# A change to a kernel

A Trainium2 kernel in raw Bass. Each change is traced through the code before it is run; then its result is given, and at the end why.

## The inputs

From the reference program:

~~~python
D_MODEL = 1024
BATCH = 1
SEQ = 1024
DEPTH = 2
GRID_W = 64
CTX_LEN = 256
EPS = 1e-6
NEG_INF = -1e30
HEAD_DIM = 64
N_Q_HEADS = (D_MODEL // 2) // HEAD_DIM
N_KV_HEADS = N_Q_HEADS // 4
Q_GROUP = N_Q_HEADS // N_KV_HEADS
WINDOW = 128
BLOCK = 128
ROPE_BASE = 10000.0
ATT_WIDTH = N_Q_HEADS * HEAD_DIM
KV_WIDTH = N_KV_HEADS * HEAD_DIM
GM_WIDTH = D_MODEL // 2
GM_GROUPS = 8
GM_GROUP_DIM = GM_WIDTH // GM_GROUPS
CHUNK = 128
Q_END = ATT_WIDTH
KV_END = Q_END + 2 * KV_WIDTH
IN_WIDTH = KV_END + 2 * GM_WIDTH
MIX_WIDTH = ATT_WIDTH + GM_WIDTH
POOL_SIZES = (2, 4, 8, 16)
POOL_GROUPS = len(POOL_SIZES)
POOL_GROUP_DIM = D_MODEL // POOL_GROUPS
D_FF_DENSE = 256 * ((8 * D_MODEL // 3 + 255) // 256)
N_EXPERTS = 8
TOP_K = 2
D_FF_EXPERT = 7 * D_MODEL // 2
N_EVEN = (DEPTH + 1) // 2
N_ODD = DEPTH // 2
kernel_name = "hybrid_window_gmlp_pool_moe_dit"
_drawn_inputs = setup_inputs
def setup_inputs(seed: int = 0) -> dict:
    key = jax.random.key(seed)
    ks = jax.random.split(key, 24)
    D = D_MODEL
    f32 = jnp.float32
    nrm = lambda k, shp, s: jax.random.normal(k, shp, f32) * s
    return {
        "x": nrm(ks[0], (BATCH, SEQ, D), 1.0),
        "c": nrm(ks[1], (BATCH, D), 1.0),
        "ctx": nrm(ks[2], (BATCH, CTX_LEN, D), 1.0),
        "c_ctx": nrm(ks[3], (D,), 1.0),
        "w_ada": nrm(ks[4], (DEPTH, D, 6 * D), D ** -0.5),
        "b_ada": nrm(ks[5], (DEPTH, 6 * D), 0.02),
        "w_in": nrm(ks[6], (N_EVEN, D, IN_WIDTH), D ** -0.5),
        "attn_sink": nrm(ks[7], (N_EVEN, N_Q_HEADS), 1.0),
        "gm_gain": 1.0 + nrm(ks[8], (N_EVEN, GM_WIDTH), 0.1),
        "gm_w_s": nrm(ks[9], (N_EVEN, GM_GROUPS, CHUNK, CHUNK), CHUNK ** -0.5),
        "gm_b_s": 1.0 + nrm(ks[10], (N_EVEN, GM_GROUPS, CHUNK), 0.1),
        "w_out": nrm(ks[11], (N_EVEN, MIX_WIDTH, D), MIX_WIDTH ** -0.5),
        "ffn_w_gate": nrm(ks[12], (N_EVEN, D, D_FF_DENSE), D ** -0.5),
        "ffn_w_up": nrm(ks[13], (N_EVEN, D, D_FF_DENSE), D ** -0.5),
        "ffn_w_down": nrm(ks[14], (N_EVEN, D_FF_DENSE, D), D_FF_DENSE ** -0.5),
        "pool_w": nrm(ks[15], (N_ODD, POOL_GROUPS, POOL_GROUP_DIM, POOL_GROUP_DIM), POOL_GROUP_DIM ** -0.5),
        "pool_scale": 1.0 + nrm(ks[16], (N_ODD, D), 0.1),
        "router_w": nrm(ks[17], (N_ODD, D, N_EXPERTS), D ** -0.5),
        "moe_w_gate": nrm(ks[18], (N_ODD, N_EXPERTS, D, D_FF_EXPERT), D ** -0.5),
        "moe_w_up": nrm(ks[19], (N_ODD, N_EXPERTS, D, D_FF_EXPERT), D ** -0.5),
        "moe_w_down": nrm(ks[20], (N_ODD, N_EXPERTS, D_FF_EXPERT, D), D_FF_EXPERT ** -0.5),
        "final_gain": 1.0 + nrm(ks[21], (D,), 0.1),
    }
def setup_inputs(seed=0):
    import zlib
    import numpy as np
    out = dict(_drawn_inputs(seed))
    spreads = {}
    factors = {'attn_sink': 31.127}
    for name, (base, spread) in spreads.items():
        noise = np.random.default_rng([zlib.crc32(name.encode()), seed]).standard_normal(out[name].shape)
        drawn = base * np.exp(spread * noise) if base else spread * noise
        out[name] = __import__('jax').numpy.asarray(drawn.astype(out[name].dtype))
    for name, factor in factors.items():
        out[name] = (out[name] * factor).astype(out[name].dtype)
    return out
~~~

## The kernel

This version passes the check below. Parts that the changes do not touch are left out, as marked.

~~~python
from contextlib import ExitStack
import numpy as np
import concourse.bass as bass
from concourse import mybir
P = 128
D = 1024
SEQ = 1024
CTX_LEN = 256
DEPTH = 2
GRID_W = 64
EPS = 1e-6
NEG_INF = -1e30
# ... lines 13 to 31 left out
TC = CTX_LEN // P
CHUNK_FF = 256
FB = CHUNK_FF // P
TOKENS = 512
TILES_PASS = TOKENS // P
# ... lines 37 to 40 left out
WIDTHS = (128, 144, 160) + tuple(range(256, TOKENS + 1, ROUND))
MAX_PASSES = N_EXPERTS + (TOP_K * SEQ - N_EXPERTS) // TOKENS
# ... lines 43 to 45 left out
def constants():
# ... lines 47 to 63 left out
    tile = [slice(i * P, (i + 1) * P) for i in range(TX)]
# ... lines 65 to 71 left out
    out["half_starts"] = (np.arange(TOKENS // ROUND) * 2 * ROUND).astype(f)
# ... lines 73 to 80 left out
    def sem(name):
        used.append(nc.alloc_semaphore(f"{phase}_{name}"))
        return used[-1]
    ctx.callback(clear)
    return sem
def modulation_phase(nc, mod, dram, keep, first_load):
    F, R = mybir.dt.float32, mybir.dt.float32r
    ACT, ALU = mybir.ActivationFunctionType, mybir.AluOpType
    ctx = ExitStack()
    with ctx:
        def sb(n, s, d=F):
            return ctx.enter_context(nc.sbuf_tensor(f"mod_{n}", s, d))
# ... lines 93 to 97 left out
        sem = phase_semaphores(nc, ctx, "mod")
        WBUF = 3
        w_sb = [sb(f"w{i}", [P, KD, 512]) for i in range(WBUF)]
        b_sb = [sb(f"b{i}", [P, 512]) for i in range(WBUF)]
        x_sb = sb("x", [P, TX + TC, D])
        c_col = sb("c", [P, 2, KD])
        c_silu = keep["c_silu"]
        lhs_mixed = sb("lhs_mixed", [P, KD, P])
        wide = [sb(f"wide{i}", [P, 512]) for i in range(2)]
        square = sb("square", [P, D])
        sums = sb("sums", [P, TX + TC])
        eps = sb("eps", [P, 1])
# ... lines 110 to 115 stand in the diff
        small_ld, x_ld = sem("small_ld"), [sem(f"x_ld{i}") for i in range(3)]
        w_ld = [sem(f"w_ld{i}") for i in range(WBUF)]
        silu, lhs, wide_mm, wide_out, col_mm, col_out = (
# ... lines 119 to 124 stand in the diff
        @block.sync
        def _(sp):
            sp.dma_start(c_col[:, 0, :], mod["c"].rearrange("a (k p) -> p (a k)", p=P)).then_inc(small_ld, 16)
            sp.dma_start(c_col[:, 1, :], mod["c_ctx"].rearrange("(k p) -> p k", p=P)).then_inc(small_ld, 16)
            sp.dma_start(keep["ident"][:, :], dram["ident"]).then_inc(small_ld, 16)
            x_tiles = mod["x"].rearrange("a (t p) d -> p (a t) d", p=P)
            def load_w(n):
                s = slice(n * 512, (n + 1) * 512)
                sp.dma_start(w_sb[n % WBUF][:, :, :], mod["w_ada"][0, :, s].rearrange("(k p) f -> p k f", p=P))\
# ... lines 134 to 144 left out
        def _(pe):
# ... lines 146 to 157 left out
                if n >= 2:
                    pe.wait_ge(col_out, n - 1)
                for j in range(4):
                    last = pe.matmul(col_ps[n % 2][:, j, :], wide[n % 2][:, j * P:(j + 1) * P],
                                     keep["ident"][:, 0:65:64], start=True, stop=True)
                last.then_inc(col_mm, 1)
            def turn():
                i = 0
                for g, (first, tiles, _) in enumerate(GROUPS):
# ... lines 167 to 173 stand in the diff
                        last.then_inc(turned, 1)
                        i += 1
            pe.wait_ge(small_ld, 48)
            for n in range(CHUNKS):
                products(n)
                if n >= 1:
                    columns(n - 1)
            columns(CHUNKS - 1)
            turn()
        @block.scalar
        def _(act):
# ... lines 185 to 187 left out
            for g, (first, tiles, _) in enumerate(GROUPS):
                act.wait_ge(x_ld[g], 16)
                for t in range(first, first + tiles):
                    if t:
                        act.wait_ge(squared, t)
                    act.activation(square[:, :], x_sb[:, t, :], ACT.Square, accum_out=sums[:, t:t + 1]).then_inc(squared, 1)
                act.wait_ge(squared, first + tiles)
                act.activation(root[:, first:first + tiles], sums[:, first:first + tiles], ACT.Sqrt, scale=1.0 / D,
                               bias=eps[:, 0:1]).then_inc(rooted, 1)
            act.wait_ge(col_out, CHUNKS)
            i = 0
# ... lines 199 to 212 stand in the diff
        def _(dve):
            dve.memset(eps[:, :], EPS).then_inc(eps_ok, 1)
            dve.wait_ge(silu, 1)
            dve.tensor_copy(lhs_mixed[:, :, 0:P // 2], c_silu[:, 0, :].unsqueeze(2).to_broadcast([P, KD, P // 2]))
            dve.tensor_copy(lhs_mixed[:, :, P // 2:P], c_silu[:, 1, :].unsqueeze(2).to_broadcast([P, KD, P // 2]))\
               .then_inc(lhs, 1)
            def sums_of(n):
                dve.wait_ge(wide_mm, n + 1)
                if n >= 2:
                    dve.wait_ge(col_mm, n - 1)
                dve.tensor_tensor(wide[n % 2][:, :], wide_ps[n % 2][:, :], b_sb[n % WBUF][:, :], ALU.add).then_inc(wide_out, 1)
            def columns_of(n):
                dve.wait_ge(col_mm, n + 1)
                vec, half = n // 2, (n % 2) * 4
                dve.tensor_scalar(keep["attn_cols"][:, 1 - vec, half:half + 4], col_ps[n % 2][:, :, 0], float(vec), None, ALU.add)
                dve.tensor_scalar(keep["attn_cols"][:, 3 - vec, half:half + 4], col_ps[n % 2][:, :, 1], float(vec), None, ALU.add)\
# ... lines 229 to 233 left out
            def normalize(g):
                first, tiles, _ = GROUPS[g]
                dve.wait_ge(rooted, g + 1)
                dve.reciprocal(rstd[:, first:first + tiles], root[:, first:first + tiles]).then_inc(inverted, 1)
                dve.wait_ge(inverted, g + 1)
                for t in range(first, first + tiles):
                    dve.tensor_scalar(x_sb[:, t, :], x_sb[:, t, :], rstd[:, t:t + 1], None, ALU.mult).then_inc(normed, 1)
            chunk(0)
            chunk(1)
            normalize(0)
            for n in range(2, CHUNKS):
                chunk(n)
            normalize(1)
# ... lines 247 to 258 stand in the diff
    ACT, ALU = mybir.ActivationFunctionType, mybir.AluOpType
    ctx = ExitStack()
    with ctx:
        def sb(n, s, d=F):
            return ctx.enter_context(nc.sbuf_tensor(f"proj_{n}", s, d))
        def ps(n, s):
            bank = ctx.enter_context(nc.psum_tensor(f"proj_{n}_ps", [P, 512], F))
            if len(s) == 3:
                return bank[:, 0:s[1] * s[2]].rearrange("p (a b) -> p a b", a=s[1])
            return bank[:, 0:s[1]]
        sem = phase_semaphores(nc, ctx, "proj")
# ... lines 270 to 282 left out
        turn_ps = [ps(f"turn{i}", [P, 4, P]) for i in range(2)]
# ... lines 284 to 290 left out
        rounded, split, mm, turned, turned_out, ready, chain, squared = (
            sem(n) for n in ("rounded", "split", "mm", "turned", "turned_out", "ready", "chain", "squared"))
# ... lines 293 to 322 left out
        def _(pe):
            def turn(u):
# ... lines 325 to 330 left out
                for j in range(4):
                    last = pe.transpose(turn_ps[i % 2][:, j, :], roped[i % 2][:, j * P:(j + 1) * P].bitcast(F),
                                        keep["ident"][:, :])
                last.then_inc(turned, 1)
# ... lines 335 to 344 left out
            for u, (i, t) in enumerate(UNITS):
                pe.wait_ge(split, i + 1)
# ... lines 347 to 349 left out
                here = slice(t * P, (t + 1) * P)
                for k in range(KD):
                    wh, wl = w_hi[i % 2][:, k, :], w_lo[i % 2][:, k, :]
                    pe.matmul(bank[:, :], keep["x_hi"][:, k, here], wh, start=(k == 0), stop=False)
                    pe.matmul(bank[:, :], keep["x_hi"][:, k, here], wl, start=False, stop=False)
                    last = pe.matmul(bank[:, :], keep["x_lo"][:, k, here], wh, start=False, stop=(k == KD - 1))
# ... lines 356 to 362 left out
        def _(act):
            def round_piece(i):
# ... lines 365 to 370 left out
                act.activation(w_hi[i % 2][:, :, :], raw[i % 2][:, :, :], ACT.Copy).then_inc(rounded, 1)
            def copy_turned(u):
                i = turns.index(u)
                piece, t = PIECES[UNITS[u][0]], UNITS[u][1]
                act.wait_ge(turned, i + 1)
                if i == 0:
                    act.wait_ge(summed, SUMS)
                if piece == "kv" and t == 0:
                    act.wait_ge(vec_mm, PROJ_VECTORS)
                    act.activation(keep["vec_part"][:, :], vec_ps[0:VEC_ROWS, :], ACT.Copy).then_inc(vec_out, 1)
                if piece[0] == "q":
                    to = keep["q_parts"][:, 4 * int(piece[1]):4 * int(piece[1]) + 4, t * P:(t + 1) * P]
                    act.activation(to, turn_ps[i % 2][:, :, :], ACT.Copy, scale=float(HEAD) ** -0.5).then_inc(turned_out, 1)
                else:
                    act.activation(keep["k_parts"][:, :, t * P:(t + 1) * P], turn_ps[i % 2][:, :, :], ACT.Copy)\
# ... lines 386 to 408 left out
        def _(dve):
# ... lines 410 to 414 left out
            def rest(i):
                dve.wait_ge(rounded, i + 1)
                dve.tensor_tensor(w_lo[i % 2][:, :, :], raw[i % 2][:, :, :], w_hi[i % 2][:, :, :].bitcast(F), ALU.subtract)\
                   .then_inc(split, 1)
# ... lines 419 to 449 left out
            for u, (i, t) in enumerate(UNITS):
# ... lines 451 to 455 left out
                if who[u] != "dve":
                    continue
# ... lines 458 to 463 left out
                if n >= 2:
                    dve.wait_ge(turned, n - 1)
                if PIECES[i] != "kv":
                    rotate(u, t, 4)
                    whole = with_cos[:, :].rearrange("p (h f) -> p h f", h=4)
                    upper, lower = (roped[n % 2].rearrange("p (h s f) -> p h s f", h=4, s=2)[:, :, s, :] for s in range(2))
                    link(dve.tensor_copy(upper, whole))
                    dve.tensor_tensor(lower, whole, upper.bitcast(F), ALU.subtract).then_inc(ready, 1)
                    continue
# ... lines 473 to 477 left out
                whole = with_cos[:, 0:P].rearrange("p (h f) -> p h f", h=2)
                parts = roped[n % 2].rearrange("p (h s d f) -> p h s d f", h=2, s=2, d=2)
                for d in range(2):
                    last = dve.tensor_copy(parts[:, :, 0, d, :], whole)
                link(last)
                for d in range(2):
                    last = dve.tensor_tensor(parts[:, :, 1, d, :], whole, parts[:, :, 0, d, :].bitcast(F), ALU.subtract)
                last.then_inc(ready, 1)
        @block.gpsimd
        def _(pool):
# ... lines 488 to 490 left out
            for j in range(MOD_LOADS):
# ... lines 492 to 494 left out
                rows = slice(j % 2 * D // 2, (j % 2 + 1) * D // 2)
# ... lines 496 to 499 left out
def attention_phase(nc, sink, w_ada, b_ada, gm, dram, keep):
    F, R = mybir.dt.float32, mybir.dt.float32r
    ACT, ALU, AX = mybir.ActivationFunctionType, mybir.AluOpType, mybir.AxisListType
    ctx = ExitStack()
    with ctx:
        def sb(n, s, d=F):
            return ctx.enter_context(nc.sbuf_tensor(f"att_{n}", s, d))
        def ps(n, s):
            return ctx.enter_context(nc.psum_tensor(f"att_{n}_ps", s, F))
        sem = phase_semaphores(nc, ctx, "att")
# ... lines 510 to 513 left out
        def top_sb(n, s, d=F):
            return ctx.enter_context(nc.sbuf_tensor(f"att_{n}", s, d, side="right"))
# ... lines 516 to 531 left out
        turn_ps = ps("turn", [P, 1024])
        out_ps = [ps(f"out{i}", [P, 512]) for i in range(2)]
        ld, made, scored, chain, minus_ok, exp_ok = (sem(n) for n in ("ld", "made", "scored", "chain", "minus", "exp"))
        turned, copied, valued, scaled, inverse_ok, written = (
            sem(n) for n in ("turned", "copied", "valued", "scaled", "inverse_ok", "written"))
# ... lines 537 to 547 left out
        def _(sp):
            sp.dma_start(prob[0][:, 0:3 * P], dram["mask"]).then_inc(ld, 16)
            sp.dma_start(sinks[:, :], sink[0, :].partition_broadcast(P)).then_inc(ld, 16)
            def load_mod(j):
# ... lines 552 to 554 left out
                rows = slice(j % 2 * D // 2, (j % 2 + 1) * D // 2)
# ... lines 556 to 571 left out
            for b in range(W_OUT_BLOCKS):
                k = slice(b * W_OUT_ROWS, (b + 1) * W_OUT_ROWS)
# ... lines 574 to 577 left out
        def _(pe):
            def score(s):
# ... lines 580 to 592 left out
                blocks = slice(1 if first == n * P else 0, (last - first) // P, 2)
# ... lines 594 to 596 left out
            def turn(s):
# ... lines 598 to 602 left out
                for j in range((last - first + CTX) // P):
                    x = pe.transpose(turn_ps[:, FAR + j * P:FAR + (j + 1) * P], prob[s % PROBS][:, j * P:(j + 1) * P],
                                     keep["ident"][:, :])
                x.then_inc(turned, 1)
            def value(g, quarter):
# ... lines 608 to 610 left out
                cols = slice(side * HEAD, (side + 1) * HEAD)
# ... lines 612 to 615 left out
                tiles = [(j, TX + j) for j in range(TC)] + [(TC + j, first // P + j) for j in range((last - first) // P)]
                parts = [(odd, m) for odd in range(2) for m in range(len(tiles))]
                for odd, m in parts[quarter * len(parts) // 4:(quarter + 1) * len(parts) // 4]:
                    at, tile = tiles[m]
                    out = out_ps[g % 2][odd * HEAD:(odd + 1) * HEAD, 0:GROUP // 2 * P].rearrange("p (a q) -> p a q", q=P)
                    x = pe.matmul(out, keep["v"][:, tile, cols], prob_t[g % 2][:, at, odd:GROUP:2, :],
                                  start=(m == 0), stop=(m == len(tiles) - 1))
# ... lines 623 to 723 left out
        def _(act):
            act.wait_ge(ld, 32)
            act.activation(ident_r[:, :], keep["ident"][:, :], ACT.Copy).then_inc(made, 1)
            act.activation(mask_r[:, :], prob[0][:, 0:3 * P], ACT.Copy).then_inc(made, 1)
            act.wait_ge(v_made, 2)
            act.activation(v_root[:, :], v_sum[:, :], ACT.Sqrt, scale=1.0 / GM, bias=eps[:, 0:1]).then_inc(v_rooted, 1)
            def exps(s):
# ... lines 731 to 734 left out
                if s >= PROBS:
                    act.wait_ge(turned, s - PROBS + 1)
# ... lines 737 to 739 left out
            def copy_turned(s):
# ... lines 741 to 743 left out
                act.wait_ge(turned, s + 1)
                if g >= 2:
                    act.wait_ge(valued, g - 1)
                act.activation(prob_t[g % 2][:, 0:keys // P, h, :],
                               turn_ps[:, FAR:FAR + keys].rearrange("p (a q) -> p a q", q=P), ACT.Copy).then_inc(copied, 1)
# ... lines 749 to 754 left out
            for half in range(2):
                act.wait_ge(w_turned, half + 1)
                act.activation(keep["w_s_t"][:, 4 * half:4 * half + 4, :], w_s_ps[:, 4 * half:4 * half + 4, :], ACT.Copy)
# ... lines 758 to 764 left out
def mixer_output_phase(nc, gm, ffn_w, dram, keep):
    F, R = mybir.dt.float32, mybir.dt.float32r
    ACT, ALU = mybir.ActivationFunctionType, mybir.AluOpType
    ctx = ExitStack()
    with ctx:
        def sb(n, s, d=F):
            return ctx.enter_context(nc.sbuf_tensor(f"mix_{n}", s, d))
# ... lines 772 to 776 left out
        sem = phase_semaphores(nc, ctx, "mix")
# ... lines 778 to 782 left out
        first = ctx.enter_context(nc.sbuf_tensor("mix_first", [VEC_ROWS, 2, P], F, side="right"))
# ... lines 784 to 787 left out
        eps, ssum, sroot, srstd = (
            ctx.enter_context(nc.sbuf_tensor(f"mix_{n}", [P, w], F, side="right"))
# ... lines 790 to 798 left out
        turn_ps = [ps(f"turn{i}", [P, 4, P]) for i in range(2)]
        y_ps = [ps(f"y{i}", [P, 512]) for i in range(4)]
        col_ps, gate_ps = turn_ps[1].rearrange("p a b -> p (a b)")[:, 0:4 * VEC_ROWS].rearrange("p (j r) -> p j r", r=VEC_ROWS), y_ps[2:4]
# ... lines 802 to 804 left out
        turned, cat_rounded, cat_split, y_mm, y_read, x_ok, squared, s_root, s_rstd, x_normed = (
            sem(n) for n in ("turned", "cat_rounded", "cat_split", "y_mm", "y_read", "x_ok", "squared", "s_root",
# ... lines 807 to 812 left out
        def by_feature(t, half):
            return keep["att"][:, :, t * P:(t + 1) * P] if half == 0 else turn_ps[t % 2][:, :, :]
        assert nc.sbuf_base <= keep["ffn_x_at"] and keep["ffn_x_at"] + KD * 2 * (TOKENS + CHUNK_FF) * 4 <= nc.sbuf_top
# ... lines 816 to 849 left out
        def _(pe):
# ... lines 851 to 863 left out
            def turn(t):
# ... lines 865 to 870 left out
                for j in range(4):
                    x = pe.transpose(turn_ps[t % 2][:, j, :], keep["u"][:, t, j * P:(j + 1) * P], keep["ident"][:, :])
                x.then_inc(turned, 1)
# ... lines 874 to 882 left out
            def first_tile(b):
                pe.wait_ge(w_split, b + 1)
                pe.wait_ge(cat_split, 1 + b * KB // 4)
                for k in range(b * KB, (b + 1) * KB):
                    for half in range(2):
                        bank, cols = y_ps[half], slice(half * 512, (half + 1) * 512)
# ... lines 889 to 893 left out
            def project(t):
# ... lines 895 to 899 left out
                for half in range(2):
# ... lines 901 to 904 left out
                    cols = slice(half * 512, (half + 1) * 512)
# ... lines 906 to 925 left out
        def _(act):
            def round_w(b):
                k = slice(b * KB, (b + 1) * KB)
                act.wait_ge(w_ld[b], 16)
                act.activation(w_hi[:, k, :], w_raw[:, k, :], ACT.Copy).then_inc(w_rounded, 1)
            def round_half(t, half):
                if half:
                    act.wait_ge(turned, t + 1)
                if t >= 2 and half == 0:
                    act.wait_ge(y_mm, t - 1)
                act.activation(cat_hi[t % 2][:, 4 * half:4 * half + 4, :], by_feature(t, half), ACT.Copy)\
# ... lines 937 to 940 left out
            def norm(t):
# ... lines 942 to 948 left out
                act.activation(x_norm[t], x_new[t % 2][:, :], ACT.Copy, scale=srstd[:, t:t + 1]).then_inc(x_normed, 1)
            def ready_tokens(k):
# ... lines 951 to 953 left out
                act.activation(ffn_x_raw[:, k, 1, :], tok_ps[k % 2][:, :], ACT.Identity, scale=ffn_cols[:, 0, k:k + 1],
                               bias=ffn_cols[:, 1, k:k + 1]).then_inc(tok_whole, 1)
                act.wait_ge(tok_whole, k + 1)
                act.activation(ffn_x[:, k, 0, :], ffn_x_raw[:, k, 1, :], ACT.Copy).then_inc(tok_rounded, 1)
# ... lines 958 to 960 left out
            for half in range(2):
                act.wait_ge(gate_mm, half + 1)
                act.activation(keep["gate0"][:, half * 512:(half + 1) * 512], gate_ps[half][:, :], ACT.Copy).then_inc(gate_ok, 1)
# ... lines 964 to 973 left out
        def _(dve):
            dve.memset(eps[:, :], EPS).then_inc(eps_ok, 1)
            def rest_w(b):
                k = slice(b * KB, (b + 1) * KB)
                dve.wait_ge(w_rounded, b + 1)
                dve.tensor_tensor(w_lo[:, k, :], w_raw[:, k, :], w_hi[:, k, :].bitcast(F), ALU.subtract).then_inc(w_split, 1)
            def gate(g):
                cols = slice(g * HEAD, (g + 1) * HEAD)
# ... lines 982 to 984 left out
            def rest_half(t, half):
                dve.wait_ge(cat_rounded, 2 * t + half + 1)
                dve.tensor_tensor(cat_lo[t % 2][:, 4 * half:4 * half + 4, :], by_feature(t, half),
                                  cat_hi[t % 2][:, 4 * half:4 * half + 4, :].bitcast(F), ALU.subtract).then_inc(cat_split, 1)
# ... lines 989 to 1014 left out
            def split_tokens(k):
                dve.wait_ge(tok_rounded, k + 1)
                dve.tensor_tensor(ffn_x[:, k, 1, :], ffn_x_raw[:, k, 1, :], ffn_x[:, k, 0, :].bitcast(F), ALU.subtract)\
# ... lines 1018 to 1043 left out
def pool_phase(nc, pool_scale, ident, dram, keep):
    F, R = mybir.dt.float32, mybir.dt.float32r
    ACT, ALU = mybir.ActivationFunctionType, mybir.AluOpType
    ctx = ExitStack()
    with ctx:
        def sb(n, s, d=F):
            return ctx.enter_context(nc.sbuf_tensor(f"pool_{n}", s, d))
# ... lines 1051 to 1055 left out
        sem = phase_semaphores(nc, ctx, "pool")
# ... lines 1057 to 1075 left out
        turn_ps = [ps(f"turn{i}", [P, 4, P]) for i in range(2)]
        y_ps = [ps(f"y{i}", [P, 512]) for i in range(4)]
        turned, turned_out = sem("turned"), sem("turned_out")
# ... lines 1079 to 1100 left out
        def _(pe):
            def difference(t):
# ... lines 1103 to 1109 left out
                for g in range(G):
                    cols = slice(g * GD, (g + 1) * GD)
# ... lines 1112 to 1121 left out
            def turn(t):
                for half in range(2):
# ... lines 1124 to 1126 left out
                    for j in range(4):
                        k = 4 * half + j
                        m = pe.transpose(turn_ps[half][:, j, :], diff[t % 2][:, k * P:(k + 1) * P], ident[:, :])
                    m.then_inc(turned, 1)
# ... lines 1131 to 1150 left out
        def _(act):
# ... lines 1152 to 1159 left out
            def round_h(t):
                if t >= READY:
                    act.wait_ge(h_ok, t + 1 - READY)
                act.activation(h_hi[:, t, :], h[t % READY], ACT.Copy).then_inc(h_rounded, 1)
# ... lines 1164 to 1166 left out
            def copy(t):
                for half in range(2):
                    act.wait_ge(diffed, 2 * t + half + 1)
                    if t >= 2:
                        act.wait_ge(turned, 2 * (t - 1))
                    act.activation(diff[t % 2][:, half * 512:(half + 1) * 512], diff_ps[half][:, :], ACT.Copy)\
                       .then_inc(copied, 1)
            def copy_turned(t):
                for half in range(2):
                    act.wait_ge(turned, 2 * t + half + 1)
                    if t >= 2:
                        act.wait_ge(y_mm, t - 1)
                    act.activation(diff_t[t % 2][:, 4 * half:4 * half + 4, :], turn_ps[half][:, :, :], ACT.Copy)\
                       .then_inc(turned_out, 1)
            def norm(t):
# ... lines 1182 to 1184 left out
                act.activation(x_norm[:, t, :], x[:, t, :], ACT.Copy, scale=rstd[:, TX + t:TX + t + 1]).then_inc(normed, 1)
            round_h(0)
            act.activation(band_hi[:, :, :, :], band[:, :, :, :], ACT.Copy).then_inc(tables_ok, 1)
            round_h(1)
            act.activation(edge_hi[:, :, :, :], edge[:, :, :, :], ACT.Copy).then_inc(tables_ok, 1)
# ... lines 1190 to 1207 left out
        def _(dve):
# ... lines 1209 to 1230 left out
            def split_h(t):
                dve.wait_ge(h_rounded, t + 1)
                dve.tensor_tensor(h_lo[:, t, :], h[t % READY], h_hi[:, t, :].bitcast(F), ALU.subtract).then_inc(h_split, 1)
# ... lines 1234 to 1236 left out
            dve.tensor_tensor(band_lo[:, :, 0:3:2, :], band[:, :, 0:3:2, :], band_hi[:, :, 0:3:2, :].bitcast(F), ALU.subtract)\
# ... lines 1238 to 1246 left out
            for t in range(TX):
# ... lines 1248 to 1260 left out
                for half in range(2):
                    cols = slice(half * 512, (half + 1) * 512)
# ... lines 1263 to 1270 left out
def routing_phase(nc, router_w, dram, keep):
    F, I = mybir.dt.float32, mybir.dt.int32
    ACT, ALU, AX = mybir.ActivationFunctionType, mybir.AluOpType, mybir.AxisListType
    ctx = ExitStack()
    with ctx:
        def sb(n, s, d=F):
            return ctx.enter_context(nc.sbuf_tensor(f"route_{n}", s, d))
# ... lines 1278 to 1282 left out
        sem = phase_semaphores(nc, ctx, "route")
        E = N_EXPERTS
        router = sb("router", [P, KD, E])
        before = sb("before", [P, P])
# ... lines 1287 to 1291 left out
        h = [sb(f"h{i}", [P, TOKENS]) for i in range(2 * KD)]
# ... lines 1293 to 1310 left out
        M = MAX_PASSES_PAD
        started, ended, here, part, counts = (sb(n, [P, M, E]) for n in ("started", "ended", "here", "part", "counts"))
        count, above, table_f = sb("count", [P, M]), sb("above", [P, M, len(WIDTHS)]), sb("table_f", [P, 2, M])
        width_of = sb("width_of", [P, len(WIDTHS)])
        half_of, halves = sb("half_of", [P, TOKENS // ROUND]), sb("halves", [P, E, TOKENS // ROUND])
# ... lines 1316 to 1324 left out
        turn_ps = [ps(f"turn{i}", [P, TOKENS]) for i in range(3)]
        logit_t_ps = [ps(f"logit_t{g}", [P, TOKENS]) for g in range(2)]
# ... lines 1327 to 1329 left out
        list_ps = turn_ps[0]
        ld, turned, h_ok, logit_mm, chain, exp_ok, either_ok, ranked, placed, listed = (
            sem(n) for n in ("ld", "turned", "h_ok", "logit_mm", "chain", "exp_ok", "either_ok", "ranked",
# ... lines 1333 to 1349 left out
        def _(pe):
# ... lines 1351 to 1358 left out
            for g in range(2):
                for k in range(KD):
# ... lines 1361 to 1363 left out
                    for t in range(4):
                        m = pe.transpose(turn_ps[i % 3][:, t * P:(t + 1) * P], x[:, 4 * g + t, k * P:(k + 1) * P],
                                         keep["ident"][:, :])
                    m.then_inc(turned, 1)
# ... lines 1368 to 1385 left out
        def _(act):
            for i in range(2 * KD):
                k = i % KD
                act.wait_ge(turned, i + 1)
                act.activation(h[i][:, :], turn_ps[i % 3][:, :], ACT.Identity, scale=keep["moe_cols"][:, 0, k:k + 1],
# ... lines 1391 to 1394 left out
        def _(dve):
# ... lines 1396 to 1402 left out
            for g in range(2):
                dve.wait_ge(logit_t_mm, g + 1)
                dve.tensor_copy(logits_t[:, g * TOKENS:(g + 1) * TOKENS], logit_t_ps[g][0:E, :]).then_inc(logit_t_out, 1)
# ... lines 1406 to 1421 left out
            dve.tensor_tensor(gap[:, :], best[:, :, 1], best[:, :, 0], ALU.subtract).then_inc(gap_ok, 1)
# ... lines 1423 to 1434 left out
            dve.tensor_scalar(small["over"][:, :], chose, float(TOKENS), None, ALU.is_gt)
            dve.tensor_tensor(halves[:, :, :], chose.unsqueeze(2).to_broadcast([P, E, TOKENS // ROUND]),
                              half_of[:, :].unsqueeze(1).to_broadcast([P, E, TOKENS // ROUND]), ALU.is_gt)
# ... lines 1438 to 1440 left out
            link(dve.tensor_scalar(small["gap2"][:, :], small["half"][:, :], float(-ROUND), float(TOKENS), ALU.mult, ALU.add))
            link(dve.tensor_tensor(small["gap2"][:, :], small["gap2"][:, :], small["over"][:, :], ALU.mult))
            link(dve.tensor_scalar(small["room"][:, :], small["gap2"][:, :], -1.0, float(TOKENS), ALU.mult, ALU.add))
# ... lines 1444 to 1446 left out
            link(dve.tensor_tensor(starts[:, :], ends[:, :], small["passes"][:, :], ALU.subtract))
# ... lines 1448 to 1450 left out
            link(dve.scalar_tensor_tensor(slots[:, :, :], over_tiles(starts[:, :]), float(TOKENS), ranks[:, :, :],
# ... lines 1452 to 1459 left out
            dve.tensor_tensor(hot[:, :, :], from_tile[:, :, 0:L], from_tile[:, :, 1:L + 1], ALU.subtract)
# ... lines 1461 to 1464 left out
            link(dve.tensor_tensor(above_lane[:, :].rearrange("p (i t) -> p i t", i=TOP_K),
                                   token_f[:, :].unsqueeze(1).to_broadcast([P, TOP_K, TX]),
                                   lane_no[:, :].rearrange("p (i t) -> p i t", i=TOP_K), ALU.subtract))
            link(dve.tensor_tensor(in_tile[:, :, 0, :], above_lane[:, :].unsqueeze(2).to_broadcast([P, M2, L]),
                                   spare_starts[:, :].unsqueeze(1).to_broadcast([P, M2, L]), ALU.subtract))
# ... lines 1470 to 1477 left out
            link(dve.tensor_tensor(part[:, :, :], by_expert(starts[:, :]), by_pass, ALU.subtract))
            dve.tensor_tensor(here[:, :, :], started[:, :, :], ended[:, :, :], ALU.mult)
# ... lines 1480 to 1482 left out
            link(dve.tensor_tensor(counts[:, :, :], counts[:, :, :], here[:, :, :], ALU.mult))
            dve.reduce_sum(count[:, :], counts[:, :, :], AX.X)
            link(dve.tensor_tensor(part[:, :, :], here[:, :, :], by_expert(expert_of[:, :]), ALU.mult))
# ... lines 1486 to 1495 left out
def output_phase(nc, keep, out):
    F, I = mybir.dt.float32, mybir.dt.int32
    ACT, ALU = mybir.ActivationFunctionType, mybir.AluOpType
    ctx = ExitStack()
    with ctx:
        def sb(n, s, d=F):
            return ctx.enter_context(nc.sbuf_tensor(f"out_{n}", s, d))
        sem = phase_semaphores(nc, ctx, "out")
# ... lines 1504 to 1513 left out
        def _(pool):
            for stored in keep["out_st"]:
                pool.wait_ge(stored, 16 * TX // 2)
            whole = out.rearrange("a s d -> (a s) d")
            for t in range(N):
                pool.wait_ge(done, t + 1)
                pool.indirect_dma_start(whole, bass.IndirectOffsetOnAxis(ap=keep["row_now"][:, t:t + 1], axis=0), x[t], None,
# ... lines 1521 to 1548 left out
def expert_mlp_phase(nc, name, shape, weights, columns, ident, rows_of, y_rows, table, aside=None, gate_row=None, results=None, y_out=None, x_rows=None, early=None, pooled=None, x2=None, pool_mod=None):
    F, R = mybir.dt.float32, mybir.dt.float32r
# ... lines 1551 to 1554 left out
    with ctx:
        def sb(n, s, d=F):
            return ctx.enter_context(nc.sbuf_tensor(f"{name}_{n}", s, d))
        def ps(n):
            return ctx.enter_context(nc.psum_tensor(f"{name}_{n}", [P, TOKENS], F))
# ... lines 1560 to 1562 left out
        sem = phase_semaphores(nc, ctx, name)
# ... lines 1564 to 1571 left out
        x = sb("x", [P, KD, 2, TOKENS], R)
# ... lines 1573 to 1578 left out
        h_full = sb("h_full", [P, FB, TOKENS])
        x_full = h_full
        h = [sb(f"h{i}", [P, FB, 2, TOKENS], R) for i in range(2)]
        y_t = sb("y_t", [P, KD, TOKENS])
# ... lines 1583 to 1628 left out
        def each_width(eng, who, body):
            if table is None:
                for p in range(passes):
                    body(p, TOKENS, False, lambda follows: None)
# ... lines 1633 to 1658 left out
            with nc.body(head, valid_engines=this):
# ... lines 1660 to 1668 left out
                for k, width in enumerate(WIDTHS):
                    with nc.body(node(k + 1, k + 1), valid_engines=this):
                        leaving = body(p, width, 2 * width < TOKENS - 2 * ROUND, load_width)
# ... lines 1672 to 1802 left out
        def _(pe):
# ... lines 1804 to 1825 left out
            def hidden(p, c, par, width, narrow):
# ... lines 1827 to 1829 left out
                for f in range(FB):
                    for bank, w_hi, w_lo, split, freed, done in (
                            (g_ps[f], g_hi[par], g_lo[par], g_split, silu_done, g_done),
                            (u_ps[f], u_hi[par], u_lo[par], u_split, h_whole, u_done)):
                        if f == 0:
                            pe.wait_ge(split, n + W0 + 1)
# ... lines 1836 to 1857 left out
            def turn_result(p, width, narrow):
                tiles = -(-width // P)
                if narrow:
                    pe.wait_ge(y_whole, p + 1)
                for t in range(tiles):
# ... lines 1863 to 1865 left out
                    for half in range(2):
# ... lines 1867 to 1872 left out
                        final = t == tiles - 1 and half == 1
                        last.then_inc(y_turned, KD - (2 * tiles - 1) if final else 1)
            def hidden_few(p, c, par):
# ... lines 1876 to 1881 left out
                for side, split in enumerate((g_split, u_split)):
                    pe.wait_ge(split, n + W0 + 1)
# ... lines 1884 to 1898 left out
            def down_few(p, c, par):
# ... lines 1900 to 1909 left out
                for half in range(2):
                    cols = slice(half * 512, (half + 1) * 512)
# ... lines 1912 to 1953 left out
        def _(act):
            act.sem_inc(silu_done, H0)
            act.sem_inc(y_left, O0)
            def round_up(n, par, raw, hi, loaded, rounded, freed, count):
                act.wait_ge(freed, count)
                act.wait_ge(loaded[par], (n - par) * 8 + 16)
                act.activation(hi[par][:, :, :], raw[par][:, :, :], ACT.Copy).then_inc(rounded, 1)
# ... lines 1961 to 1979 left out
            def round_hidden(p, c, par, f, width):
# ... lines 1981 to 1983 left out
                act.activation(h[par][:, f, 0, 0:width], h_full[:, f, 0:width], ACT.Copy).then_inc(h_rounded, 1)
            def ready_tokens(p):
                act.wait_ge(u_done, p * C * FB + U0)
                act.wait_ge(h_split, p * C * FB + H0)
                for k in range(KD):
                    act.wait_ge(x_turned, p * KD + k + 1 + X0)
                    act.wait_ge(x_split, p * KD + k - 1 + 2)
                    act.activation(x_full[:, k % 2, :], x_ps[k % 4][:, :], ACT.Identity,
                                   scale=columns[:, 0, k:k + 1], bias=columns[:, 1, k:k + 1]).then_inc(x_whole, 1)
                    act.wait_ge(x_whole, p * KD + k + 1)
                    act.activation(x[:, k, 0, :], x_full[:, k % 2, :], ACT.Copy).then_inc(x_rounded, 1)
# ... lines 1995 to 1997 left out
            def round_few(p, c, par):
# ... lines 1999 to 2001 left out
                act.activation(h[par][:, :, 0, 0:P], u_ps[par][:, 0:CHUNK_FF].rearrange("p (f q) -> p f q", f=FB), ACT.Copy)\
# ... lines 2003 to 2021 left out
            def one_pass(p, width, narrow, load_width):
# ... lines 2023 to 2036 left out
                def pooled_squares(tiles):
                    act.wait_ge(pool_x_ld, TILES_PASS * 16)
                    act.wait_ge(y_stored[1], 16)
                    for t in tiles:
# ... lines 2041 to 2065 left out
                tiles = -(-width // P)
                for t in range(TILES_PASS):
                    if t < tiles:
# ... lines 2069 to 2072 left out
                        act.activation(y_out[:, t, 0:D // 2], y_ps[2 * t % 4][:, :], ACT.Copy, scale=weight_at(t))\
                           .then_inc(y_left, TILES_PASS - tiles + 1 if t == tiles - 1 else 1)
# ... lines 2075 to 2088 left out
        def _(dve):
# ... lines 2090 to 2102 left out
            def rest(n, par, raw, hi, lo, rounded, split):
                dve.wait_ge(rounded, n + 1)
                dve.tensor_tensor(lo[par][:, :, :], raw[par][:, :, :], hi[par][:, :, :].bitcast(F), ALU.subtract).then_inc(split, 1)
# ... lines 2106 to 2118 left out
            def add_up(p, c, f, width):
                dve.wait_ge(u_done, (p * C + c) * FB + f + 1 + U0)
                add_halves(h_full[:, f, TOKENS // 2:TOKENS // 2 + width], u_ps[f], width)
            def whole(p, c, f, width, narrow):
                n = p * C + c
                up = u_ps[f][:, 0:width]
                if narrow:
                    up = h_full[:, f, TOKENS // 2:TOKENS // 2 + width]
# ... lines 2127 to 2131 left out
            def rest_hidden(p, c, par, f, width):
                n = p * C + c
                dve.wait_ge(h_rounded, n * FB + f + 1)
                dve.tensor_tensor(h[par][:, f, 1, 0:width], h_full[:, f, 0:width], h[par][:, f, 0, 0:width].bitcast(F),
                                  ALU.subtract).then_inc(h_split, 1)
# ... lines 2137 to 2147 left out
            def split_tokens(p, k):
                dve.wait_ge(x_rounded, p * KD + k + 1)
                dve.tensor_tensor(x[:, k, 1, :], x_full[:, k % 2, :], x[:, k, 0, :].bitcast(F),
                                  ALU.subtract).then_inc(x_split, 1)
# ... lines 2152 to 2156 left out
            def rest_few(p, c, par):
                dve.wait_ge(h_rounded, (p * C + c + 1) * FB)
                dve.tensor_tensor(h[par][:, :, 1, 0:P], u_ps[par][:, 0:CHUNK_FF].rearrange("p (f q) -> p f q", f=FB),
                                  h[par][:, :, 0, 0:P].bitcast(F), ALU.subtract).then_inc(h_split, FB)
            def pass_of_few(p, load_width):
# ... lines 2162 to 2178 left out
                for half in range(2):
                    cols = slice(half * 512, (half + 1) * 512)
# ... lines 2181 to 2186 left out
            def one_pass(p, width, narrow, load_width):
# ... lines 2188 to 2192 left out
                def step(c, par, share=2, rest_next=True):
# ... lines 2194 to 2199 left out
                    whole(p, c, 0, width, narrow)
# ... lines 2201 to 2209 left out
                    whole(p, c, 1, width, narrow)
# ... lines 2211 to 2262 left out
                tiles = -(-width // P)
                for t in range(tiles):
# ... lines 2265 to 2268 left out
                    dve.tensor_scalar(y_out[:, t, D // 2:D], y_ps[(2 * t + 1) % 4][:, :], weight_at(t), None, ALU.mult)\
                       .then_inc(y_right, TILES_PASS - tiles + 1 if t == tiles - 1 else 1)
# ... lines 2271 to 2282 left out
def backbone(nc, a, tables, out):
    F, R, I = mybir.dt.float32, mybir.dt.float32r, mybir.dt.int32
    dram = dict(tables)
    for name, shape, dtype in (("pool_mod", [4, D], F), ("x2", [SEQ, D], F), ("x3", [SEQ + TOKENS, D], F),
                               ("xn", [SEQ + TOKENS, D], F)):
        dram[name] = nc.dram_tensor(f"scratch_{name}", shape, dtype).ap()
    outer = ExitStack()
    with outer:
        outer.enter_context(nc.allow_non_contiguous_dma(reason="small vectors and tables, one number to a partition"))
        def sb(stack, n, s, d=F):
            return stack.enter_context(nc.sbuf_tensor(n, s, d))
        keep = {
            "ident": sb(outer, "ident", [P, P]),
            "ffn_cols": sb(outer, "ffn_cols", [P, 3, KD]),
            "moe_cols": sb(outer, "moe_cols", [P, 3, KD]),
            "weight": sb(outer, "weight", [P, TOP_K, TX]),
            "token_of": sb(outer, "token_of", [P, LISTED_TILES], I),
# ... lines 2300 to 2312 left out
        with left:
            keep["attn_cols"] = left.enter_context(nc.sbuf_tensor("attn_cols", [P, 4, KD], F))
            keep["c_silu"] = left.enter_context(nc.sbuf_tensor("c_silu", [P, 2, KD], F))
            with right:
# ... lines 2317 to 2349 left out
                with nc.sbuf_tensor("mod_sum", [P, len(REST_VECTORS) - PROJ_VECTORS, D], F) as keep["mod_sum"]:
# ... lines 2351 to 2401 left out
        class results:
# ... lines 2403 to 2405 left out
            def name_rows(pool, p):
                here = bass.ds(p * TILES_PASS, TILES_PASS)
                pool.tensor_copy(keep["row_now"][:, :], keep["token_of"][:, here]).then_inc(named, 1)
# ... lines 2409 to 2416 left out
            def finish_rows(pool):
                ALU = mybir.AluOpType
                tiles, square, gain = keep["out_early"][:, 0:2, :], keep["out_early"][:, 2, :], keep["out_gain"]
                mean, guess, part = (keep["out_norm"][:, i * TX:(i + 1) * TX] for i in range(3))
                whole = out.rearrange("a (t p) d -> (a t) p d", p=P)
# ... lines 2422 to 2426 left out
                def load(n):
# ... lines 2428 to 2430 left out
                    pool.dma_start(tiles[:, n % 2, :], dram["x3"][t * P:(t + 1) * P, :]).then_inc(keep["out_ld"][n % 2], 16)
# ... lines 2432 to 2454 left out
                for t in range(TX):
# ... lines 2456 to 2459 left out
                    pool.dma_start(whole[t], x).then_inc(keep["out_st"][t % 2], 16)
# ... lines 2461 to 2496 left out
~~~

## The check

Each version is built for the chip and then run in the instruction-level simulator with its race detector on. The run must end, and the outputs must be finite and agree with the reference within bounds. A version can fail by a data race, a semaphore race, a deadlock, NaN or inf, wrong values, a read of memory that it has not written, or a refusal by the build. The simulator fills memory that was never written with NaN and refuses most reads of bytes that still belong to an earlier tile. The race detector takes semaphore waits and drains, with what follows from them, as order. Queue order serves between TensorE's matmuls and transposes, except in the row-tile case below; on another engine it does not order a compute instruction's write after an earlier compute instruction's read, whatever the distance. It also counts as data races, when nothing orders them, two engines on one PSUM bank and 32-partition quadrant, reads included; two matmuls from different row tiles of one tiling mode into one bank and quadrant; and two Pool instructions in which different Q7 cores both read or both write the same 16 partitions, the cores being counted from each operand's start partition. A wait on an engine's compute instruction covers its earlier compute instructions. Most reads of SBUF or PSUM bytes last written under another tensor's name are refused, padding included.

## Change 1, to the kernel above

~~~diff
--- before.py
+++ after.py
@@ -110,6 +110,7 @@
         root = sb("root", [P, TX + TC])
         rstd = sb("rstd", [P, TX + TC])
         x_full = sb("x_full", [P, 2, TOKENS])
+        x_dve = sb("x_dve", [P, TOKENS])
         wide_ps = [ps(f"wide{i}", [P, 512]) for i in range(2)]
         col_ps = [ps(f"col{i}", [P, 4, 2]) for i in range(2)]
         turn_ps = [ps(f"turn{i}", [P, TOKENS]) for i in range(3)]
@@ -119,6 +120,11 @@
             sem(n) for n in ("silu", "lhs", "wide_mm", "wide_out", "col_mm", "col_out"))
         squared, rooted, inverted, normed, eps_ok = (sem(n) for n in ("squared", "rooted", "inverted", "normed", "eps_ok"))
         turned, whole, rounded, split = sem("turned"), sem("whole"), sem("rounded"), sem("split")
+        dve_whole, dve_rounded = sem("dve_whole"), sem("dve_rounded")
+        def on_dve(i):
+            return i % 4 == 3
+        def of_act(i):
+            return i - (i + 1) // 4
         CHUNKS = 2 * D // 512
         GROUPS = [(0, 4, 0), (4, 4, 0), (TX, TC, 2)]
         block = ctx.enter_context(nc.Block())
@@ -167,7 +173,10 @@
                     pe.wait_ge(normed, first + tiles)
                     for k in range(KD):
                         if i >= 3:
-                            pe.wait_ge(whole, i - 2)
+                            if on_dve(i - 3):
+                                pe.wait_ge(dve_whole, (i - 3) // 4 + 1)
+                            else:
+                                pe.wait_ge(whole, of_act(i - 2))
                         for t in range(tiles):
                             last = pe.transpose(turn_ps[i % 3][:, t * P:(t + 1) * P],
                                                 x_sb[:, first + t, k * P:(k + 1) * P], keep["ident"][:, :])
@@ -199,14 +208,18 @@
             for first, tiles, col in GROUPS:
                 w = tiles * P
                 for k in range(KD):
+                    if on_dve(i):
+                        i += 1
+                        continue
+                    n = of_act(i)
                     act.wait_ge(turned, i + 1)
-                    if i >= 2:
-                        act.wait_ge(split, i - 1)
-                    act.activation(x_full[:, i % 2, 0:w], turn_ps[i % 3][:, 0:w], ACT.Identity,
+                    if n >= 2:
+                        act.wait_ge(split, n - 1)
+                    act.activation(x_full[:, n % 2, 0:w], turn_ps[i % 3][:, 0:w], ACT.Identity,
                                    scale=keep["attn_cols"][:, col, k:k + 1], bias=keep["attn_cols"][:, col + 1, k:k + 1])\
                        .then_inc(whole, 1)
-                    act.wait_ge(whole, i + 1)
-                    act.activation(keep["x_hi"][:, k, first * P:first * P + w], x_full[:, i % 2, 0:w], ACT.Copy)\
+                    act.wait_ge(whole, n + 1)
+                    act.activation(keep["x_hi"][:, k, first * P:first * P + w], x_full[:, n % 2, 0:w], ACT.Copy)\
                        .then_inc(rounded, 1)
                     i += 1
         @block.vector
@@ -247,12 +260,22 @@
             columns_of(CHUNKS - 1)
             normalize(2)
             i = 0
-            for first, tiles, _ in GROUPS:
+            for first, tiles, col in GROUPS:
                 for k in range(KD):
-                    dve.wait_ge(rounded, i + 1)
-                    here = slice(first * P, (first + tiles) * P)
-                    dve.tensor_tensor(keep["x_lo"][:, k, here], x_full[:, i % 2, 0:tiles * P],
-                                      keep["x_hi"][:, k, here].bitcast(F), ALU.subtract).then_inc(split, 1)
+                    here, w = slice(first * P, (first + tiles) * P), tiles * P
+                    if on_dve(i):
+                        dve.wait_ge(turned, i + 1)
+                        dve.tensor_scalar(x_dve[:, 0:w], turn_ps[i % 3][:, 0:w], keep["attn_cols"][:, col, k:k + 1],
+                                          keep["attn_cols"][:, col + 1, k:k + 1], ALU.mult, ALU.add).then_inc(dve_whole, 1)
+                        dve.wait_ge(dve_whole, i // 4 + 1)
+                        dve.tensor_copy(keep["x_hi"][:, k, here], x_dve[:, 0:w]).then_inc(dve_rounded, 1)
+                        dve.wait_ge(dve_rounded, i // 4 + 1)
+                        dve.tensor_tensor(keep["x_lo"][:, k, here], x_dve[:, 0:w], keep["x_hi"][:, k, here].bitcast(F), ALU.subtract)
+                    else:
+                        n = of_act(i)
+                        dve.wait_ge(rounded, n + 1)
+                        dve.tensor_tensor(keep["x_lo"][:, k, here], x_full[:, n % 2, 0:w],
+                                          keep["x_hi"][:, k, here].bitcast(F), ALU.subtract).then_inc(split, 1)
                     i += 1
 def projection_phase(nc, w_in, w_ada, dram, keep):
     F, R = mybir.dt.float32, mybir.dt.float32r
~~~

### Trace

1. The hunks, in order.
- Hunk 1 adds `x_dve`, [P, 512] F, 2048 bytes per partition.
- Hunk 2 adds semaphores `dve_whole` and `dve_rounded`, and the index functions `on_dve(i)` (i % 4 == 3) and `of_act(i)` = i - (i+1)//4.
- Hunk 3 changes the PE's wait before it reuses `turn_ps[i % 3]`: `dve_whole` or `whole`, by the owner of item i-3.
- Hunk 4 makes ACT skip every fourth item and index `x_full`, `whole`, `split` and `rounded` by n = `of_act(i)`.
- Hunk 5 makes DVE run items 3, 7, 11, 15, 19, 23 entirely, through `x_dve`, and take only the subtraction of the others.

2. Item numbers. `GROUPS` has three entries and KD is 8 (D/P), so i runs 0 to 23. DVE owns 3, 7, 11, 15, 19, 23; ACT owns the other 18. For ACT items `of_act` gives 0→0, 1→1, 2→2, 4→3, 5→4, 6→5, 8→6, 22→17. This is a dense ordinal, so n is right wherever hunks 4 and 5 call it, both being under "not on_dve(i)". For DVE items it gives 3→2, 7→5: the same value as the ACT item just before. As a count of ACT items below i it would have to be 3 and 6 there. Any call with a DVE argument needs care.

3. Operands of the new DVE instructions. `dve.tensor_scalar(x_dve[:, 0:w], turn_ps[i % 3][:, 0:w], ...)` has one PSUM tensor input, and two [P,1] scalars from `attn_cols`, both F, so the rule that two pointer scalars share a dtype holds. DVE may read PSUM. The copy writes `x_hi` in its rounded type, as ACT did. The subtraction has both inputs in SBUF over all 128 partitions, the same start quadrant. All are legal. The space total cannot be formed, since allocations are left out; growth is 2 KiB.

4. Does DVE read `attn_cols` before its own earlier writes are complete? The Trainium skill's VectorE page says a same-engine read after a write needs a wait. Item 3 is DVE's first such read. Before it DVE executes `dve.wait_ge(rounded, n + 1)` for item 0, and ACT's first rounding follows `act.wait_ge(col_out, CHUNKS)`. So the chain is DVE's column writes, `col_out`, ACT, `rounded`, DVE. Ordered.

5. Inside a DVE item: copy waits `dve_whole` ≥ i//4+1 (1 for item 3, 6 for item 23), subtraction waits `dve_rounded` at the same count. Each semaphore has one incrementing instruction per DVE item, so both read-after-write pairs are closed.

6. `x_dve` is single-buffered and its subtraction carries no increment. Can item 7 overwrite it while item 3's subtraction reads? Between them DVE handles item 6 and waits `rounded` ≥ 6 (n = 5). ACT reached that rounding after `act.wait_ge(split, n - 1)`, that is `split` ≥ 4, which is item 4's subtraction (n = 3), issued on DVE after item 3's subtraction. A wait on that instruction covers earlier ones, so the overwrite is ordered. The same holds in each round: item 22 (n = 17) waits `split` ≥ 16, which is n = 15, item 20, issued after item 19.

7. `x_full` in ACT: n = 2 waits `split` ≥ 1 (n = 0 was read), n = 3 (item 4) waits 2, n = 17 waits 16. Slot n % 2 is free each time, and `act.wait_ge(whole, n + 1)` orders the rounding after the affine.

8. PE reuse of `turn_ps`, run by hand. Item i writes the slot last used by item i-3.
- i = 3: item 0, ACT; waits `whole` ≥ of_act(1) = 1. Item 0 is increment 1. Correct.
- i = 4: item 1, ACT; waits of_act(2) = 2. Correct.
- i = 5: item 2, ACT; waits of_act(3) = 3 - 4//4 = 2. Item 2 has n = 2, and its affine is `whole` increment number 3. The wait is one short.
- i = 6: item 3, DVE; waits `dve_whole` ≥ 1. Correct.
- i = 7: item 4 (n = 3); waits of_act(5) = 4. Correct.
- i = 9: item 6 (n = 5, increment 6); waits of_act(7) = 7 - 2 = 5. One short again.
- i = 21: item 18 (n = 14, increment 15); waits of_act(19) = 14. One short.
- i = 23: item 20 (n = 15); waits of_act(21) = 21 - 5 = 16. Correct.

9. Does something else order item 2's read before item 5's transposes? At i = 5 the PE's printed waits so far are `normed` ≥ 4, and `whole` ≥ 1, 2, 2. `normed` is incremented by DVE's `normalize`, which precedes DVE's item loop altogether. The next `normed` wait is at i = 8, after item 5. `whole` = 2 is item 1's affine on ACT, which is before item 2's affine on that queue and says nothing of it. `dve_whole` is first waited at i = 6. Nothing closes it.

10. Timing of that pair. After `whole` = 2 the PE may run items 4 and 5 back to back. ACT meanwhile has item 1's rounding, then `split` ≥ 1, then item 2's affine reading `turn_ps[2][:, 0:512]`. By the skill's ACTIVATE figures, 186 ns + 0.833·N or more, each 512-wide ACTIVATE takes over half a microsecond, so item 5's four transposes into the same 2 KiB of PSUM can land before or during the read. That is an unordered write against a read of the same bytes by two engines, also the same bank and quadrants. It recurs at i = 9, 13, 17 and 21.

11. Deadlock? Every awaited count is reachable: the short waits are looser than needed, and DVE item 3 needs only `turned` ≥ 4, which needs `whole` ≥ 1. No cycle appears. The last subtraction (item 23) has no increment, and the verdict does not rest on it.

12. Weighing. The off-by-one in `of_act(i - 2)` when i-2 is a DVE item leaves the PE's overwrite of `turn_ps[2]` at i = 5 unordered with ACT's read of item 2. The lack of order holds on every schedule. Overwritten values might follow, but the detector would meet the race first. The forecast is a data race.

Verdict before the run: it fails with a data race (chance of passing: 4 in 100).

### Result

The version failed with a data race.

~~~text
PsumBankConflict: PSUM bank conflict (core 0): Activation READ(mod_turn2_ps) and the earlier PE WRITE(mod_turn2_ps) both use PSUM bank 6, partitions 0-31, and nothing orders them: the earlier instruction is PE instruction #72 and engine Activation is only synchronized with PE instructions through #60.
Prior Instruction I-160 :  PE Matmult out=[dt.float32@mod_turn2_ps_set+384:[[512, 128], [1, 128]]] in=[dt.float32@ident_set:[[128, 128], [1, 128]], dt.float32@mod_x_set+3712:[[10240, 128], [1, 128]]] start_tensor_calc=True stop_tensor_calc=True is_transpose=True tile_size=(128, 128) tile_position=(0, 0)  update:S[mod_turned]++1
Current Instruction I-281 : ACT Activation wait:S[mod_split]>=1 out=[dt.float32@mod_x_full_set:[[1024, 128], [1, 512]]] in=[dt.float32@mod_turn2_ps_set:[[512, 128], [1, 512]], dt.float32@attn_cols_set+10:[[32, 128], [1, 1]], dt.float32@attn_cols_set+2:[[32, 128], [1, 1]], 0] func=ActivationFunctionType.Identity  update:S[mod_whole]++1
~~~

## Trying a fix

Steps 8 and 9 found this fault at i = 5. PE instruction #72 is item 5's last transpose into `mod_turn2_ps`; the Activation read, waiting `mod_split` >= 1, is item 2. Activation is ordered with PE only through #60. The PE wait must count the affine of item i-3: `of_act(i - 3) + 1`.

~~~diff
--- before.py
+++ after.py
@@ -177,5 +177,5 @@
                                 pe.wait_ge(dve_whole, (i - 3) // 4 + 1)
                             else:
-                                pe.wait_ge(whole, of_act(i - 2))
+                                pe.wait_ge(whole, of_act(i - 3) + 1)
                         for t in range(tiles):
                             last = pe.transpose(turn_ps[i % 3][:, t * P:(t + 1) * P],
~~~

`of_act` now gets only items that ACT owns: the counts at i = 5, 9 and 21 become 3, 6 and 15, and the others stay. At i = 5, `whole` needs `split` >= 1, which needs only item 0, so no cycle forms; at i = 9, item 3 on DVE needs only `turned` >= 4. The remaining risks are the 2 KiB of `x_dve` and the end of the phase, where the last subtraction carries no increment. Both look small. Chance of passing: 90 in 100.

The patched version passed the check.

The run confirms that the one changed line removes the reported race and that no fault behind it stops the check; the patched version was not run on a chip. The patch cures the fault and gives up nothing of the change. The forecast's "the others stay" is false: the counts at i = 13 and 17 also rise, from 8 to 9 and from 11 to 12. The count could instead be mended inside `of_act`.

## Why change 1 failed

The rule, from the message and the check's text, is that two engines on one PSUM bank and quadrant need an order, reads included. Before the change `pe.wait_ge(whole, i - 2)` was exact, because ACT owned every item and item i-3 was increment i-2. The Trainium skill's PSUM page says such a collision raises an error and can return wrong data, so a run on the chip could go wrong too (not run).

The trace in hindsight. The forecast of the failing run was right, and step 8 decided it, with step 9 finding nothing else that orders the pair. Step 2 had already flagged the values 2 and 5 where 3 and 6 were needed. Step 9's list of the PE's printed waits is short: `pe.wait_ge(small_ld, 48)` and `pe.wait_ge(col_out, n - 1)` are printed too, but both come before `turn()` and do not order this pair, so its conclusion stands. Step 11 and the try name only item 3's own wait, `turned` >= 4; on DVE's queue it also stands behind the subtractions of items 0 to 2, which wait for `rounded` up to 3. Those need no later item, so there is still no cycle.

Two closings lean on left-out lines: step 4 on the increment of `col_out`, whose line is not printed, and step 3 on the declared type of `x_hi`. The patched version's pass settles those doubts, and steps 5 to 7, for the simulator. The recurrences at i = 9, 13, 17 and 21 were not reported separately, and the same line removes them.

To carry over. When a change splits one engine's items between two engines and turns an item number into a per-engine count, evaluate the mapping at the other engine's items too wherever it serves as a wait threshold: a right index for owned items can be one short as a count.
